# A change to a kernel

A Trainium2 kernel in Tile. Each change is traced through the code before it is run; then its result is given, and at the end why.

## The inputs

From the reference program:

~~~python
D_MODEL = 1024
BATCH = 1
SEQ = 256
DEPTH = 1
HEAD_DIM = 64
N_ATTN_HEADS = (D_MODEL // 2) // HEAD_DIM
ATTN_WIDTH = N_ATTN_HEADS * HEAD_DIM
MOBA_BLOCK = 256
MOBA_TOPK = 3
Q_CHUNK = 128
SGU_WIDTH = D_MODEL // 2
N_SGU_GROUPS = 8
SGU_GROUP_DIM = SGU_WIDTH // N_SGU_GROUPS
SGU_CHUNK = 128
D_FF = 4 * D_MODEL
N_MOD = 6
IN_WIDTH = 3 * ATTN_WIDTH + 2 * SGU_WIDTH + 2 * D_MODEL
EPS = 1e-6
_first_inputs = first_inputs
_narrow_inputs = first_inputs
DEPTH_2 = 2
GRID_W = 64
CTX_LEN = 256
MLA_HEADS = 8
Q_LORA = 256
KV_LORA = 128
QK_NOPE = 64
QK_ROPE = 32
V_HEAD = 64
QK_HEAD = QK_NOPE + QK_ROPE
ROPE_BASE = 10000.0
Q_BLOCK = 128
FNET_GROUPS = 4
FNET_GROUP_DIM = 64
FNET_C = FNET_GROUPS * FNET_GROUP_DIM
CONV_C = 256
CONV_W = 31
N_BRANCH = 3
PEER_HEADS = 8
N_KEYS = 128
N_EXPERTS = N_KEYS * N_KEYS
D_KEY = 128
PEER_TOPK = 16
PEER_CHUNK = 128
KV_IN = KV_LORA + QK_ROPE
REST_SPLITS = [Q_LORA, Q_LORA + FNET_C, Q_LORA + FNET_C + 2 * CONV_C]
def setup_inputs(seed=0):
    out = dict(first_inputs(seed))
    for name, value in second_inputs(seed + 1).items():
        if name != "x":
            out[name + "_2"] = value
    return out
def setup_inputs(seed=0):
    import zlib
    import numpy as np
    out = dict(_drawn_inputs(seed))
    spreads = {}
    factors = {'ctx_2': 8.0,
     'c_ctx_2': 8.0,
     'b_mod_2': 8.0,
     'g_norm1_2': 8.0,
     'g_ckv_2': 8.0,
     'w_ukv_2': 4.322,
     'g_cq_2': 8.0,
     'w_uq_2': 8.0,
     'g_qn_2': 8.0,
     'g_kn_2': 8.0,
     'b_dw_2': 8.0,
     'g_cln_2': 8.0,
     'b_cln_2': 8.0,
     'wb_attn_2': 4.219,
     'g_norm2_2': 8.0,
     'w_query_2': 3.843,
     'sub_keys_2': 3.848,
     'u_tab_2': 4.317,
     'v_tab_2': 3.868}
    for name, (base, spread) in spreads.items():
        noise = np.random.default_rng([zlib.crc32(name.encode()), seed]).standard_normal(out[name].shape)
        drawn = base * np.exp(spread * noise) if base else spread * noise
        out[name] = jnp.asarray(drawn.astype(out[name].dtype))
    for name, factor in factors.items():
        out[name] = (out[name] * factor).astype(out[name].dtype)
    return out
~~~

## The kernel

This version passes the check below. Parts that the changes do not touch are left out, as marked.

~~~python
import copy
from contextlib import contextmanager
import numpy as np
import concourse.bass as bass
import concourse.tile as tile
from concourse import mybir
F32 = mybir.dt.float32
FR = mybir.dt.float32r
BF = mybir.dt.bfloat16
HF = mybir.dt.float16
I32 = mybir.dt.int32
U32 = mybir.dt.uint32
AF = mybir.ActivationFunctionType
OP = mybir.AluOpType
AX = mybir.AxisListType
PSUM = bass.MemoryType.PSUM
D = 1024
T = 256
EPS = 1e-6
NEG = -1.0e30
NPICK = 128
# ... lines 22 to 37 stand in the diff
    return v.T
def _chunks(w, nk, cw):
    K, N = w.shape
    a = w.reshape(K // (128 * nk), nk, 128, N // cw, cw).transpose(3, 0, 2, 1, 4)
    return np.ascontiguousarray(a.reshape(N // cw, K // (128 * nk), 128, nk * cw))
def _dft():
    s = np.arange(256)
    ang = 2.0 * np.pi * ((s[:, None] * s[None, :]) % 256) / 256.0
    ct = np.cos(ang) / 16.0
    st = -np.sin(ang) / 16.0
    d = np.arange(64)
    a2 = 2.0 * np.pi * ((d[:, None] * d[None, :]) % 64) / 64.0
    bd = np.zeros((128, 256))
    for b in range(2):
        bd[b * 64:b * 64 + 64, b * 64:b * 64 + 64] = np.cos(a2) / 8.0
        bd[b * 64:b * 64 + 64, 128 + b * 64:128 + b * 64 + 64] = np.sin(a2) / 8.0
    tt = np.stack([ct, st], 1).reshape(2, 128, 2, 256).transpose(1, 0, 2, 3).reshape(128, 1024)
    return np.concatenate([bd, tt], 1)
def _rope():
    t = np.arange(256)
    row, col = t // 64, t % 64
    inv = (np.float32(10000.0) ** (-np.arange(0, 16, 2, dtype=np.float32) / np.float32(16))).astype(np.float32)
    ar = row[:, None].astype(np.float32) * inv
    ac = col[:, None].astype(np.float32) * inv
    ang = np.concatenate([ar, ar, ac, ac], 1).astype(np.float64)
    cos, sin = np.cos(ang), np.sin(ang)
# ... lines 64 to 77 left out
def _layout(inp):
    f = {k: np.asarray(v) for k, v in inp.items()}
    a = {"cst": _consts()}
    a["xT"] = np.ascontiguousarray(f["x"][0].T.reshape(8, 128, T).transpose(1, 0, 2).reshape(128, -1))
# ... lines 82 to 93 left out
    add("b_ada", _cols(f["b_ada"][0]))
# ... lines 95 to 127 left out
    for l in range(2):
# ... lines 129 to 133 left out
        a["w_ukv" + s] = _chunks(f["w_ukv_2"][l], 1, 512)
        a["w_uq" + s] = _chunks(f["w_uq_2"][l], 2, 384)
        a["wb_attn" + s] = _chunks(f["wb_attn_2"][l], 4, 256)
        a["wb_fc" + s] = np.ascontiguousarray(np.concatenate(
            [_chunks(f["wb_fnet_2"][l], 2, 256), _chunks(f["wb_conv_2"][l], 2, 256)], 3))
        a["w_out" + s] = _chunks(f["w_out_2"][l], 4, 256)
        a["w_query" + s] = _chunks(f["w_query_2"][l], 4, 256)
        sk = f["sub_keys_2"][l]
        k = np.zeros((128, 8, 256), np.float32)
        for p in range(2):
            k[p * 64:p * 64 + 64, :, p * 128:p * 128 + 128] = sk[:, p].transpose(2, 0, 1)
        a["keys" + s] = np.ascontiguousarray(k.reshape(128, 2, 1024).transpose(1, 0, 2))
        u = f["u_tab_2"][l]
        if l in GATHER:
            a["u" + s] = u
        a["uT" + s] = np.ascontiguousarray(
            u.reshape(128, 128, 8, 128).transpose(0, 3, 2, 1).reshape(128, 128, 1024))
        a["v" + s] = f["v_tab_2"][l]
    return a
class Net:
    def __init__(self, nc, tc, A, wp, cst, pp):
        self.nc, self.tc, self.A = nc, tc, A
        self.wp, self.cp, self.pp, self.sb = wp, cst, pp, None
        self.side = "left"
        self.roles = {"ps": (pp, "ps", 2), "pt": (pp, "pg", 1), "po": (pp, "ps", 2), "mods": (pp, "gacc", 1)}
# ... lines 159 to 201 stand in the diff
    def weave(self, a, b):
        wait, rate = self.weaving
        credit = 0.0
        for n, step in enumerate(a):
            yield step
            if n + 1 >= wait and b is not None and self.ready():
                credit += rate
                while credit >= 1.0 and b is not None:
                    credit -= 1.0
                    got = next(b, "end")
                    if got == "end":
                        b = None
                    else:
                        yield got
# ... lines 216 to 222 stand in the diff
            self.after(ins, self.mark)
    def after(self, ins, earlier):
        self.tc.add_manual_dep(ins.ins, earlier.name, mybir.DependencyInfo(
            mybir.DependencyClass.Sync, mybir.DependencyReason.DATA), reason="pace")
    def tile(self, shape, dt=F32, tag=None, bufs=1):
        return self.sb.tile(shape, dt, name=tag, tag=tag, bufs=bufs)
    @contextmanager
    def scope(self, name):
        old = self.sb
        with self.tc.tile_pool(name=name, bufs=1, side=self.side, reuse_waits="tile") as p:
            self.sb = p
            yield p
        self.sb = old
    @contextmanager
    def psum(self, name):
        with self.tc.tile_pool(name=name, bufs=1, space=PSUM, reuse_waits="tile") as p:
            yield p
    def ps(self, shape=(128, 512), role="ps"):
        p, tag, n = self.roles.get(role, self.roles["ps"])
        return p.tile(list(shape), F32, name=tag, tag=tag, bufs=n)
    def mt(self):
        return self.tile([128, 512], F32, tag="mt", bufs=self.mts)
    def col(self, name, i=0, n=1, rows=128):
        p, w = COLS[name]
        return self.cols[:rows, p + i:p + i + n]
    def setup(self):
        nc, A = self.nc, self.A
        self.cols = self.cp.tile([128, A["cols"].shape[1]], F32, name="cols")
        self.cst = self.cp.tile([128, C_N], F32, name="cst")
        nrow = A["rows"].shape[0]
        self.rows = self.cp.tile([128, nrow], F32, name="rows")
        self.xT = self.cp.tile([128, 8, T], F32, name="xT")
# ... lines 255 to 258 left out
        nc.scalar.dma_start(self.xT.rearrange("p a b -> p (a b)"), A["xT"])
        r = A["rows"]
        nc.scalar.dma_start(self.rows, bass.AP(tensor=r.tensor, offset=r.offset, ap=[[0, 128], [1, nrow]]))
# ... lines 262 to 271 left out
        nc.vector.tensor_tensor(self.eye32, self.bc(io[:, :32], 1, [128, 32, 32]),
                                self.bc(io[:, :32], 2, [128, 32, 32]), op=OP.is_equal)
    @staticmethod
    def bc(ap, axis, shape):
        v = ap.rearrange("p (o a) -> p o a", o=1) if axis == 1 else ap.rearrange("p (a o) -> p a o", o=1)
        return v.to_broadcast(shape)
    def wload(self, ap, n=1024):
        t = self.wp.tile([128, 1024], F32, name="w", tag="w", bufs=WB[0])
        self.nc.sync.dma_start(t[:, :n], ap)
        return t
    def wload_a(self, ap, n):
        if not self.ahead:
            return self.wload(ap, n)
        t = self.tile([128, 768], F32, tag="wa", bufs=2)
        self.nc.sync.dma_start(t[:, :n], ap)
        return t
    def wsplit(self, ap, n=1024, lo_eng=None):
        nc = self.nc
        w = self.wload(ap, n)
        hi = self.wp.tile([128, 1024], FR, name="wh", tag="wh", bufs=WB[1])
        lo = self.wp.tile([128, 1024], FR, name="wl", tag="wl", bufs=WB[2])
        self.step = nc.scalar.activation(hi[:, :n], w[:, :n], AF.Copy)
        self.turn += 1
        eng = lo_eng or (nc.gpsimd if self.low[self.turn % len(self.low)] == "P" else nc.vector)
        bg = self.ahead_mods
        bg["credit"] += bg["rate"]
        while bg["credit"] >= 1.0:
            bg["credit"] -= 1.0
            next(bg["steps"], None)
        eng.tensor_tensor(lo[:, :n], w[:, :n], hi[:, :n].bitcast(F32), op=OP.subtract)
        return hi, lo
    def mm3(self, out, a, b, start, stop):
        mm = self.nc.tensor.matmul
        mm(out, a[0], b[0], start=start, stop=False, skip_group_check=True)
        mm(out, a[0], b[1], start=False, stop=False, skip_group_check=True)
        mm(out, a[1], b[0], start=False, stop=stop, skip_group_check=True)
    def mm_feat(self, ps, ap, src, k0, nk, first, last, off=0, n=1024):
        hl = ap if isinstance(ap, tuple) else self.wsplit(ap, n)
        hv, lv = [z[:, off:off + nk * 256].rearrange("p (k c) -> p k c", k=nk) for z in hl]
        for j in range(2):
            s = slice(j * 128, j * 128 + 128)
            for k in range(nk):
                self.mm3(ps[:, j * 256:j * 256 + 256], (hv[:, k, s], lv[:, k, s]),
                         (src[0][:, k0 + k, :], src[1][:, k0 + k, :]), first and j == 0 and k == 0,
                         last and j == 1 and k == nk - 1)
    def proj_feat(self, w, src, nk):
        ps = self.ps()
        nb = w.shape[0]
        for b in range(nb):
            self.mm_feat(ps, w[b], src, b * nk, nk, b == 0, b == nb - 1)
            yield self.step
        return ps
    def proj_tok(self, w, hT):
        ps = self.ps()
        for b in range(2):
            hi, lo = self.wsplit(w[b])
            hv, lv = [z.rearrange("p (k c) -> p k c", k=4) for z in (hi, lo)]
# ... lines 329 to 333 left out
            yield self.step
        return ps
    def mods_start(self, name, cname, M):
# ... lines 337 to 339 left out
        nc.scalar.activation(ca[:, :, 0:M], self.col(cname, 0, 8 * M).rearrange("p (k m) -> p k m", m=M), AF.Silu)
    def mods(self, w, bias, ca, M, g):
        nc = self.nc
        out = self.cp.tile([128, M, 16], F32, name=f"mod_{bias}{g}")
        bp = COLS[bias][0]
        ps = self.ps(role="mods")
        for k in range(8):
            t = [self.wload(w[k, :, 2 * g + h, :]) for h in range(2)]
            for h in (1, 0):
                for i in range(2):
                    j = 2 * h + i
                    mul = nc.tensor.matmul(ps[32 * j:32 * j + 32, :], ca[:, k, :], t[h][:, i * 512:i * 512 + 512],
                                           start=(k == 0), stop=(k == 7), skip_group_check=True,
                                           tile_position=(0, 32 * j))
            yield None
        r = self.wp.tile([128, 1024], F32, name="w", tag="w", bufs=WB[0])[:, 0:512]
        nc.scalar.activation(r, ps, AF.Copy)
        p2 = self.ps(role="mods")
        for b in range(4):
            nc.tensor.transpose(p2[:, b * 128:b * 128 + 128], r[:, b * 128:b * 128 + 128], self.ident)
        pv = p2.rearrange("p (b j m) -> p j b m", b=4, j=4)
        bv = self.cols[:, bp + g * 16:bp + g * 16 + 16].rearrange("p (j b) -> p j b", j=4)
        for m in range(M):
            nc.vector.tensor_tensor(out[:, m, :].rearrange("p (j b) -> p j b", j=4), pv[:, :, :, m], bv, op=OP.add)
        self.M[bias, g] = out
    def vectors(self):
        for l, g in ((0, 0), ("a", 0), (0, 1), (0, 2), ("a", 1), ("a", 2), (1, 0), (1, 1), (1, 2)):
            if l == "a":
                yield from self.mods(self.A["w_ada"], "b_ada", self.ca["c"], 1, g)
            else:
                yield from self.mods(self.A[f"w_mod{l}"], f"b_mod{l}", self.ca["c2"], 2, g)
    def mod(self, l, g, m):
        key = ("b_ada" if l == "a" else f"b_mod{l}", g)
        while key not in self.M:
            yield next(self.ahead_mods["steps"])
        v = self.M[key][:, m, :]
        return v[:, 0:8], v[:, 8:16]
    def gs(self, scale, g):
        t = self.cp.tile([128, 8], F32, name="gs" + g)
        self.nc.vector.scalar_tensor_tensor(t, scale, 1.0, self.col(g, 0, 8), op0=OP.add, op1=OP.mult)
        return t
    def rsqrt(self, r, v, t):
        nc = self.nc
        nc.vector.tensor_scalar(r.bitcast(I32), v.bitcast(I32), -0.5, 1597463007.0, op0=OP.mult, op1=OP.add)
        for _ in range(3):
            nc.vector.tensor_tensor(t, r, r, op=OP.mult)
            nc.vector.scalar_tensor_tensor(t, t, -0.5, v, op0=OP.mult, op1=OP.mult)
            nc.vector.scalar_tensor_tensor(r, t, 1.5, r, op0=OP.add, op1=OP.mult)
    def rstd_b(self, x, nk, n):
        nc = self.nc
        ps = self.ps()
        for i in range(nk // 2):
            sq = self.mt().rearrange("p (a b) -> p a b", a=2)
            nc.scalar.activation(sq, x[:, 2 * i:2 * i + 2, :], AF.Square)
            for tt in range(2):
                for j in range(2):
                    nc.tensor.matmul(ps[:, tt:tt + 1], sq[:, j, tt * 128:tt * 128 + 128], self.ones[n][:, 0:1],
                                     start=(i + j + tt == 0), stop=(2 * i + j + tt == nk), skip_group_check=True)
        w = self.tile([128, 4, 2], F32, tag="rstd", bufs=2)
# ... lines 399 to 406 left out
    def split_tile(self, tag, nk, bufs=1):
# ... lines 408 to 425 left out
    def resid(self, x, ps, f, gate, xin=None):
        old = x[:, 2 * f:2 * f + 2, :]
        if xin is not None:
# ... lines 429 to 431 left out
        for j in range(2):
            k = 2 * f + j
            self.nc.vector.scalar_tensor_tensor(x[:, k, :], ps[:, j * 256:j * 256 + 256], gate[:, k:k + 1],
# ... lines 435 to 443 left out
    def block1(self):
        with self.scope("b1m"):
            yield from self.block1_mix(self.xT)
    def block1_mix(self, x):
        nc, A = self.nc, self.A
        shift, scale = yield from self.mod("a", 0, 0)
        hT = self.norm_mod(x, self.gs(scale, "g_mix"), shift)
        W = A["w_in"]
# ... lines 452 to 466 left out
        for c in range(4):
            pg = yield from self.proj_feat(W[14 + c], hT, 4)
            sg = self.mt()
            nc.scalar.activation(sg, pg, AF.Sigmoid)
# ... lines 471 to 480 left out
        gate = (yield from self.mod("a", 1, 0))[0]
# ... lines 482 to 489 left out
        for c in range(4):
            self.resid(x, (yield from self.proj_feat(A["w_out"][c], m, 4)), c, gate, A["xT"])
    def block1_ffn(self):
        with self.scope("b1f"), self.psum("acc") as pool:
            yield from self._block1_ffn(self.xT, pool)
    def _block1_ffn(self, x, pool):
        nc, A = self.nc, self.A
        shift = (yield from self.mod("a", 1, 0))[1]
        scale, gate = yield from self.mod("a", 2, 0)
        hT = self.norm_mod(x, self.gs(scale, "g_ffn"), shift)
        acc = pool.tile([128, 8, T], F32, name="acc")
        ps = yield from self.proj_feat(A["w_ff1"][0], hT, 4)
        for i in range(16):
# ... lines 503 to 509 left out
            for j in range(2):
# ... lines 511 to 515 left out
                yield self.step
        self.add_acc(x, acc, gate)
# ... lines 518 to 535 left out
    def attn1(self, qk, v, oT):
# ... lines 537 to 550 left out
        for h in range(8):
# ... lines 552 to 560 left out
            vc, r = slice(h * 64, h * 64 + 64), slice(h % 2 * 64, h % 2 * 64 + 64)
            nc.tensor.matmul(po[r, :], v[:, 0, vc], pT[:, 0:256], start=True, stop=False, skip_group_check=True)
            nc.tensor.matmul(po[r, 128:256], v[:, 1, vc], pT[:, 256:384], start=False, stop=True,
# ... lines 564 to 576 left out
    def sgu(self, u, vs, yT):
# ... lines 578 to 585 left out
        for e in range(2):
            nc.scalar.dma_start(bs[e * 64:e * 64 + 64], bass.AP(
                tensor=b.tensor, offset=b.offset + e * 128, ap=[[0, 64], [256, 4], [1, 128]]))
        gr = self.flat(sg[:, 6:8, :])
        g = A["g_sgu"]
        nc.scalar.dma_start(gr, bass.AP(tensor=g.tensor, offset=g.offset, ap=[[0, 128], [1, 512]]))
# ... lines 592 to 636 left out
    def head_rstd(self, ps, w, ws, st, extra):
# ... lines 638 to 641 left out
        if extra is not None:
            nc.vector.tensor_scalar(st, st, extra, None, op0=OP.add)
        self.rstd_of(st, 96)
    def latent(self, l, kps, qps):
# ... lines 646 to 648 left out
        for tt in range(2):
# ... lines 650 to 652 left out
            if qps is not None:
# ... lines 654 to 657 left out
        if qps is not None:
# ... lines 659 to 662 left out
        cT = self.tile([128, 3 if qps is not None else 1, T], F32, tag="cnT")
        for f in range(3 if qps is not None else 1):
# ... lines 665 to 670 left out
    def four_keys(self, l, lat, rope, hh, kT, v):
# ... lines 672 to 675 left out
        for tt in range(2):
            yield None
            k96 = self.tile([128, 4, 96], F32, tag="k96", bufs=self.dbl)
# ... lines 679 to 694 left out
    def four_queries(self, l, lat, rope, hh, qT):
# ... lines 696 to 699 left out
        for tt in range(2):
            yield None
            q96 = self.tile([128, 4, 96], F32, tag="k96", bufs=self.dbl)
# ... lines 703 to 716 left out
    def heads_T(self, src, dst, t0, g):
# ... lines 718 to 720 left out
        self.nc.vector.tensor_scalar(dst[0:96, :, t0:t0 + 128], pt[0:96].rearrange("p (h t) -> p h t", h=4), g,
                                     None, op0=OP.mult)
    def attend(self, qT, keys, oT, hh):
        nc = self.nc
        nk = 2 * len(keys)
        for p2 in range(2):
            hp = 2 * hh + p2
            po_t = self.ps((128, T), "po")
            for e in range(2):
# ... lines 730 to 732 left out
                for qt in range(2):
                    ps = self.ps((128, nk * 128), "sc")
                    for i, (kT, _) in enumerate(keys):
# ... lines 736 to 745 left out
                for b in range(nk):
                    nc.tensor.matmul(po_t[r, :], keys[b // 2][1][:, b % 2, h, :], pT[:, b, :], start=(b == 0),
# ... lines 748 to 751 left out
    def fourier(self, zf, fT):
# ... lines 753 to 755 left out
        ab = [self.mt().rearrange("p (a b) -> p a b", a=2) for _ in range(2)]
# ... lines 757 to 762 left out
        ps = self.ps()
# ... lines 764 to 795 left out
    def keys_only(self, l, x, m, kc, vc):
        with self.scope("keys"):
            shift, scale = yield from self.mod(l, 0, m)
# ... lines 799 to 803 left out
            for hh in range(2):
                yield from self.four_keys(l, lat, None, hh, kc[:, 4 * hh:4 * hh + 4, :], vc[:, :, 4 * hh:4 * hh + 4, :])
    def mixer(self, l, x, m, given, own, xin=None):
        with self.scope("mix"):
            yield from self._mixer(l, x, m, given, own, xin)
    def _mixer(self, l, x, m, given, own, xin):
        nc, A, s = self.nc, self.A, str(l)
        shift, scale = yield from self.mod(l, 0, m)
        hT = self.norm_mod(x, self.gs(scale, "g_norm1" + s), shift)
        W = A["w_in" + s]
# ... lines 814 to 833 left out
        m32 = x if xin is not None else self.tile([128, 8, T], F32, tag="m32")
        oT = self.split_tile("o", 4)
        def attention():
            kc, vc = given()
            for hh in range(2):
                hs = slice(4 * hh, 4 * hh + 4)
                qT = self.tile([128, 4, T], F32, tag="q4", bufs=self.hbufs)
                if own:
                    kx = self.tile([128, 4, T], F32, tag="k4", bufs=self.hbufs)
                    vx = self.tile([128, 2, 4, 64], F32, tag="v4", bufs=self.hbufs)
                    keys = [(kc[:, hs, :], vc[:, :, hs, :]), (kx, vx)]
                else:
                    keys = [(kc[:, hs, :], vc[:, :, hs, :])]
                yield from self.four_keys(l, lat, rope, hh, *keys[-1])
                yield from self.four_queries(l, lat, rope, hh, qT)
                yield from self.attend(qT, keys, oT, hh)
        def branches():
            for c in range(4):
                self.act_pair(sig, c, (yield from self.proj_feat(W[5 + c], hT, 4)), AF.Sigmoid)
            for g in range(2):
# ... lines 854 to 858 left out
                for c in range(4):
# ... lines 860 to 869 left out
                    yield self.step
        yield from self.weave(branches(), attention())
        gate = (yield from self.mod(l, 1, m))[0]
# ... lines 873 to 880 left out
        for c in range(4):
            self.resid(x, (yield from self.proj_feat(A["w_out" + s][c], mT, 4)), c, gate, xin)
# ... lines 883 to 890 left out
    def route(self, l, hT, outs):
# ... lines 892 to 895 left out
        keys = []
        for i in range(2):
            t = self.tile([128, 1024], F32, tag="keys", bufs=2)
            nc.sync.dma_start(t, A["keys" + s][i])
            keys.append(t.rearrange("p (h n) -> p h n", h=4))
        cand = self.tile([128, 8, NCAND], F32, tag="cand")
        nc.vector.memset(cand, -3.0e38)
        for tt in range(2):
            v16 = self.tile([128, 8, 2, 16], F32, tag="v16")
            i16 = self.tile([128, 8, 2, 16], U32, tag="i16")
            for hp in range(4):
                yield None
                ps = self.ps()
                for e in range(2):
                    h = 2 * hp + e
                    nc.tensor.matmul(ps[:, e * 256:e * 256 + 256], q[:, h, tt * 128:tt * 128 + 128],
                                     keys[h // 4][:, h % 4, :], start=True, stop=True, skip_group_check=True)
# ... lines 913 to 947 left out
            i12, gate = outs[tt]
# ... lines 949 to 958 left out
            nc.vector.tensor_tensor(gate, best, best[:, :, 0:1].to_broadcast([128, 8, 16]), op=OP.subtract)
            nc.scalar.activation(gate, gate, AF.Exp)
            nc.vector.tensor_reduce(gst[:, 0, :], gate, axis=AX.X, op=OP.add)
            nc.vector.reciprocal(gst[:, 1, :], gst[:, 0, :])
            nc.vector.tensor_tensor(gate, gate, self.bc(gst[:, 1, :], 2, [128, 8, 16]), op=OP.mult)
    def routes(self, keep):
        return [(self.tile([128, 2, 128], F32, tag="i12", bufs=2),
                 keep.tile([128, 8, 16], F32, name="gate", tag="gate", bufs=2)) for _ in range(2)]
    def gather_route(self, l, x, m):
        nc, A, s = self.nc, self.A, str(l)
        keep = self.sb
        eidi = [self.tile([128, 128], I32, tag="eidi", bufs=2) for _ in range(2)]
        eidT = [self.tile([128, 128], I32, tag="eidT", bufs=2) for _ in range(2)]
        ht = [self.tile([128, 1024], F32, tag="htok", bufs=2) for _ in range(2)]
        with self.scope("route"):
            routes = self.routes(keep)
            shift = (yield from self.mod(l, 1, m))[1]
            scale = (yield from self.mod(l, 2, m))[0]
            hT = self.norm_mod(x, self.gs(scale, "g_norm2" + s), shift)
            for tt in range(2):
                for f in range(2):
                    ps = self.ps()
                    for k in range(4):
                        for i in range(2):
                            nc.tensor.matmul(ps[:, k * 128:k * 128 + 128],
# ... lines 984 to 990 stand in the diff
                eid = self.tile([128, 128], F32, tag="eid")
                nc.vector.scalar_tensor_tensor(eid, i12[:, 0, :], 128.0, i12[:, 1, :], op0=OP.mult, op1=OP.add)
                nc.vector.tensor_copy(eidi[tt], eid)
                pe = self.ps((128, 128))
                self.transpose_into(pe, eid)
                nc.vector.tensor_copy(eidT[tt], pe)
        return [(eidi[tt], eidT[tt], ht[tt], routes[tt][1].rearrange("p h k -> p (h k)")) for tt in range(2)]
    def fetch(self, tab, idx):
        t = self.tile([128, 1024], F32, tag="ug", bufs=4)
        f = self.nc.gpsimd.indirect_dma_start(
            out=t, out_offset=None, in_=tab, in_offset=bass.IndirectOffsetOnAxis(ap=idx, axis=0))
        self.behind(f)
        return t, f.ins
    def gather(self, s, x, gcol, picks):
        nc, A = self.nc, self.A
        for tt in range(2):
            eidi, eidT, ht, gate = picks[tt]
            sc = self.tile([128, 128], F32, tag="sdot")
            for k in range(128):
                ut, _ = self.fetch(A["u" + s], eidi[:, k:k + 1])
                j = self.tile([128, 512], F32, tag="gz", bufs=2).bitcast(BF)
                nc.vector.scalar_tensor_tensor(j, ut, 1.0, ht, op0=OP.mult, op1=OP.mult,
                                               accum_out=sc[:, k:k + 1])
                yield None
            act = self.tile([128, 128], F32, tag="act")
            nc.scalar.activation(act, sc, AF.Gelu_apprx_tanh)
            nc.vector.tensor_tensor(act, act, gate, op=OP.mult)
            if VSUM[tt]:
                for k in range(128):
                    vt, _ = self.fetch(A["v" + s], eidi[:, k:k + 1])
# ... lines 1021 to 1040 left out
            for q in range(2):
                ga = self.ps()
                for b in range(4):
                    Z = self.tile([128, 2, 8, 32], F32, tag="gz", bufs=2)
                    for e in range(2):
                        t0 = q * 64 + e * 32 + b * 8
                        nc.vector.tensor_tensor(Z[:, e], self.eye32[:, b * 8:b * 8 + 8, :],
                                                self.bc(actT[:, t0:t0 + 8], 2, [128, 8, 32]), op=OP.mult)
# ... lines 1049 to 1059 left out
                                                       vt[e][0][:, n * 512:n * 512 + 512], start=(mm == 0),
                                                       stop=(mm == 31), skip_group_check=True, tile_position=(0, c))
                                if e == 0:
                                    self.after(mul, vt[1][1])
                        yield None
                g = self.tile([128, 512], F32, tag="gz", bufs=2)
                nc.scalar.activation(g, ga, AF.Copy)
                ps = self.ps()
                for c in range(4):
                    self.transpose_into(ps[:, c * 128:c * 128 + 128], g[:, c * 128:c * 128 + 128])
                for c in range(4):
                    for n in range(2):
                        k = 4 * n + c
                        xs = x[:, k, tt * 128 + q * 64:tt * 128 + q * 64 + 64]
                        nc.vector.scalar_tensor_tensor(xs, ps[:, c * 128 + n * 64:c * 128 + n * 64 + 64],
                                                       gcol[:, k:k + 1], xs, op0=OP.mult, op1=OP.add)
    def peer_dense(self, l, x, m, ahead, units):
        nc, A, s = self.nc, self.A, str(l)
        with self.scope("peerd"):
            iT = self.tile([128, 2, T], HF, tag="iT")
            gp = self.tile([128, 2, T], HF, tag="gp")
            hT = self.split_tile("h", 8)
            shift = (yield from self.mod(l, 1, m))[1]
            scale, gcol = yield from self.mod(l, 2, m)
            with self.scope("early") as early:
                pre = [early.tile([128, 16, T], F32, name="G", tag="G", bufs=units[0]) for _ in range(ahead)]
# ... lines 1086 to 1092 stand in the diff
                        ts = slice(tt * 128, tt * 128 + 128)
                        i12, gate = routes[tt]
                        pt = self.ps((128, 384))
                        for p in range(2):
                            self.transpose_into(pt[:, p * 128:p * 128 + 128], i12[:, p, :])
                        self.transpose_into(pt[:, 256:384], gate.rearrange("p h k -> p (h k)"))
                        for p in range(2):
                            nc.vector.tensor_copy(iT[:, p, ts], pt[:, p * 128:p * 128 + 128])
                        nc.vector.tensor_scalar(gT[:, ts], pt[:, 256:384], GSCALE, None, op0=OP.mult)
                        nc.vector.tensor_copy(gp[:, 0, ts], gT[:, ts])
                        nc.vector.tensor_tensor(gp[:, 1, ts], gT[:, ts], gp[:, 0, ts], op=OP.subtract)
                with self.scope("dense") as late:
                    yield from self.dense(s, hT, iT, gp, pre, (early, late), units, x, gcol)
    def dense(self, s, hT, iT, gp, pre, pools, units, x, gcol):
        nc, A = self.nc, self.A
        NI, TB, TG, NP = 32, 8, 16, 64
        iota = self.tile([128, 128, TB], HF, tag="iotaT")
        nc.vector.tensor_copy(iota, self.bc(self.cst[:, C_IOTA:C_IOTA + 128], 2, [128, 128, TB]))
        free = [[8 * (j + 1) for j in range(len(pre))] + [0] * (units[0] - len(pre)), [0] * units[1]]
        home, start = [], []
        for u in range(8):
            w = 1 if u < 2 or not free[0] or min(free[1]) < min(free[0]) else 0
            at = free[w].index(min(free[w]))
            home.append(w)
            if u % 2 == 0:
                start.append(max(0, 8 * u - 16))
            start[-1] = max(start[-1], free[w][at])
            free[w][at] = 8 * (u + 1)
        G = []
        def gate_rows(q, t0, n):
            if t0 == 0:
                for u in range(2 * q, 2 * q + 2):
                    G.append(pools[home[u]].tile([128, 16, T], F32, name="G", tag="G", bufs=units[home[u]]))
            isl = slice(q * NI, q * NI + NI)
            for u in range(t0, t0 + n, TG):
                ps = self.ps(role="pt")
                for v in range(u, u + TG, TB):
                    ohB = self.tile([128, 128, TB], HF, tag="ohB", bufs=2)
                    ohA = self.tile([128, NI, TB], HF, tag="ohA", bufs=2)
                    A2 = self.tile([128, 2, NI, TB], HF, tag="A2", bufs=2)
                    ts = slice(v, v + TB)
                    nc.vector.tensor_tensor(ohB, iota, self.bc(iT[:, 1, ts], 1, [128, 128, TB]), op=OP.is_equal)
                    nc.vector.tensor_tensor(ohA, iota[:, isl], self.bc(iT[:, 0, ts], 1, [128, NI, TB]),
                                            op=OP.is_equal)
                    for i in range(2):
                        nc.vector.tensor_tensor(A2[:, i], ohA, self.bc(gp[:, i, ts], 1, [128, NI, TB]), op=OP.mult)
                    for j in range(TB):
                        o = (v - u + j) * NI
                        for i in range(2):
                            nc.tensor.matmul(ps[:, o:o + NI], ohB[:, :, j], A2[:, i, :, j], start=(i == 0),
                                             stop=(i == 1), skip_group_check=True)
                pv = ps.rearrange("p (t h i) -> p h i t", h=2, i=16)
                for h in range(2):
                    nc.scalar.activation(G[2 * q + h][:, :, u:u + TG], pv[:, h], AF.Copy, scale=1.0 / GSCALE)
        def scores(j, a, role):
            ps = self.ps(role=role)
            for e in range(2):
                hi, lo = self.wsplit(A["uT" + s][2 * j + e])
                for k in range(8):
                    ks = slice(k * 128, k * 128 + 128)
                    self.mm3(ps[:, e * 256:e * 256 + 256], (hi[:, ks], lo[:, ks]), (hT[0][:, k, :], hT[1][:, k, :]),
                             e == 0 and k == 0, e == 1 and k == 7)
                yield self.step
            nc.scalar.activation(a, ps, AF.Gelu_apprx_tanh)
        def weights(j, a):
            i = 2 * j
            nc.vector.tensor_tensor(a, a, self.flat(G[i // 16][:, i % 16:i % 16 + 2, :]), op=OP.mult)
            wh = self.tile([128, 512], FR, tag="dh", bufs=2)
            wl = self.tile([128, 512], FR, tag="dl", bufs=2)
            self.split_from(wh, wl, a)
            return wh, wl
        def outputs(j, wh, wl):
            for e in range(2):
                i = 2 * j + e
                hi, lo = self.wsplit(A["v" + s][i * 128:i * 128 + 128, :], lo_eng=nc.gpsimd)
                es = slice(e * 256, e * 256 + 256)
                for d in range(8):
                    ds = slice(d * 128, d * 128 + 128)
# ... lines 1171 to 1187 stand in the diff
                yield from scores(j, made[j], "ps")
        with self.psum("acc") as pool:
            acc = pool.tile([128, 8, T], F32, name="acc")
            yield from score_of(0)
            for j in range(NP):
                w = weights(j, made[j])
                yield from score_of(j + 1)
                yield from outputs(j, *w)
                for q in range(1, 4):
                    n = 16 * q - start[q]
                    if start[q] <= j < 16 * q:
                        gate_rows(q, (j - start[q]) * (T // n), T // n)
            self.add_acc(x, acc, gcol)
    def dump(self, name, t):
# ... lines 1202 to 1284 stand in the diff
    def store(self):
        nc, A = self.nc, self.A
        for tt in range(2):
            o = self.tile([128, 1024], F32, tag="out", bufs=2)
            for f in range(2):
                ps = self.ps()
                for k in range(4):
                    self.transpose_into(ps[:, k * 128:k * 128 + 128],
                                        self.xT[:, 4 * f + k, tt * 128:tt * 128 + 128])
                nc.scalar.activation(o[:, f * 512:f * 512 + 512], ps, AF.Copy)
            nc.sync.dma_start(A["out"][tt * 128:tt * 128 + 128, :], o)
def build(nc, tc, A):
    with tc.tile_pool(name="cst", bufs=1) as cst, tc.tile_pool(name="wp", bufs=1) as wp, \
            tc.tile_pool(name="pp", bufs=1, space=PSUM) as pp:
        Net(nc, tc, A, wp, cst, pp).run()
def kernel(**inputs):
    import concourse.bacc as _bacc
    import concourse.tile as _tile
    from concourse.bass_utils import run_bass_kernel_spmd as _run
    a = _layout(inputs)
    nc = _bacc.Bacc("TRN2", target_bir_lowering=False, num_devices=1)
    arrays, A = {}, {}
    for name, arr in a.items():
        arrays[f"in_{name}_dram"] = arr
        A[name] = nc.dram_tensor(f"in_{name}_dram", arr.shape, mybir.dt.from_np(arr.dtype),
                                 kind="ExternalInput").ap()
    A["out"] = nc.dram_tensor("out_0_dram", (T, D), F32, kind="ExternalOutput").ap()
# ... lines 1312 to 1315 left out
~~~

## The check

Each version is built for the chip and then run in the instruction-level simulator with its race detector on. The run must end, and the outputs must be finite and agree with the reference within bounds. A version can fail by a data race, a semaphore race, a deadlock, NaN or inf, wrong values, a read of memory that it has not written, or a refusal by the build. The simulator fills memory that was never written with NaN and refuses most reads of bytes that still belong to an earlier tile. Tile gives a tile its slot at its first write; tiles of one tag take their slots in the order in which the code first writes them, while other ready work may be reordered; a deadlock over slots is found when the kernel is built. The race detector takes semaphore waits and drains, with what follows from them, as order. Queue order serves between TensorE's matmuls and transposes, except in the row-tile case below; on another engine it does not order a compute instruction's write after an earlier compute instruction's read, whatever the distance. It also counts as data races, when nothing orders them, two engines on one PSUM bank and 32-partition quadrant, reads included; two matmuls from different row tiles of one tiling mode into one bank and quadrant; and two Pool instructions in which different Q7 cores both read or both write the same 16 partitions, the cores being counted from each operand's start partition. A wait on an engine's compute instruction covers its earlier compute instructions. Most reads of SBUF or PSUM bytes last written under another tensor's name are refused, padding included.

## Change 1, to the kernel above

~~~diff
--- before.py
+++ after.py
@@ -22,16 +22,17 @@
 NCAND = 112
 GSCALE = 2.0 ** 15
 GATHER = (0,)
-PACE = ((1, 1, 1), (1, 2, 1.4), (1, 1, 1.0), (1, 1.3, 1.0), (1, 1, 0.8))
-LOW = (("P", "V"), "VP", "V", "V", "VP", "V")
+PACE = {"b1": (1.3, 1.3), "ffn": (1.8, 1.8), "mix0": (0.75, 0.75), "route0": (1.0, 1.0), "gate0": (1.0, 1.0),
+        "pre0": (1.0, 1.0), "out0": (1.0, 1.0), "mix1": (1.36, 1.36)}
+LOW = {"cmix": "V", "croute": "P", "keys": "V", "b1": "V", "b1r": "P", "ffn": "VP", "mix0": "VP", "route0": "VP",
+       "gate0": "P", "pre0": "P", "out0": "VP", "mix1": "V", "route1": "V", "gate1": "P", "pre1": "P", "out1": "V"}
 MIX = ((1, 2, 1, 1), (0, 4, 1, 2))
-MODS = (0.4, 0.1, 0.3)
+MODS = (0.53, 0.13, 0.51)
 WB = (4, 3, 2)
 WEAVE = ((99, 1.0), (0, 99.0), (99, 1.0))
-VSUM = (0, 1)
-RANK = (0, 0, 0)
-SHARE = ((0.3, 1.0), (0.5, 1.2))
-MTS = (3, 2)
+VSUM = (0, 0)
+SHARE = ((0.3, 1.32), (0.8, 2))
+MTS = (3, 2, 4)
 DENSE = ((2, (2, 2, 1)), (4, (4, 2, 1)))
 def _cols(v):
     v = np.asarray(v).reshape(-1, 128)
@@ -159,43 +160,37 @@
         self.step, self.mark, self.mts = None, None, 4
         self.M, self.ca, self.cpqs = {}, {}, 1
         self.steps, self.past, self.dbl = None, set(), 2
-        self.rank, self.credit = 0, 0.0
+        self.phase = None
         self.low, self.turn, self.ahead, self.hbufs = "V", 0, 0, 1
         self.weaving, self.ready = WEAVE[0], lambda: True
     def view(self, side):
         v = copy.copy(self)
         v.side = side
         return v
-    def ranked(self, steps):
-        if not self.rank:
-            return next(steps, "end")
-        with self.tc.high_priority(offset=self.rank):
-            return next(steps, "end")
+    def enter(self, phase):
+        self.phase, self.low = phase, LOW[phase]
     def advance(self):
-        got = self.ranked(self.steps)
+        got = next(self.steps, "end")
         if isinstance(got, str):
             self.past.add(got)
         return got
-    def between(self, work, side, word):
+    def between(self, work, side, word, share):
+        credit = 0.0
         while word not in side.past:
-            got = side.advance()
-            self.credit += SHARE[len(side.past) % 2][got is None]
-            while self.credit >= 1.0:
-                self.credit -= 1.0
-                if self.ranked(work) == "end":
+            credit += share[side.advance() is None]
+            while credit >= 1.0:
+                credit -= 1.0
+                if next(work, "end") == "end":
                     return
     def until(self, word):
         while word not in self.past:
             self.advance()
-    def alongside(self, lead, side, rate):
+    def alongside(self, lead, side):
         credit = 0.0
-        while True:
-            step = self.ranked(lead)
-            if step == "end":
-                return
+        for step in lead:
             if step is not None:
                 side.mark = step.ins
-            credit += rate[min(len(side.past), len(rate) - 1)]
+            credit += PACE[self.phase][step is None]
             while credit >= 1.0:
                 credit -= 1.0
                 side.advance()
@@ -216,7 +211,7 @@
         if b is not None:
             yield from b
     def alone(self, lead):
-        while self.ranked(lead) != "end":
+        for _ in lead:
             pass
     def behind(self, ins):
         if self.mark is not None:
@@ -984,7 +979,6 @@
                                              hT[i][:, 4 * f + k, tt * 128:tt * 128 + 128].bitcast(F32),
                                              self.ident, start=(i == 0), stop=(i == 1), skip_group_check=True)
                     nc.scalar.activation(ht[tt][:, f * 512:f * 512 + 512], ps, AF.Copy)
-            self.rank = RANK[0]
             yield from self.route(l, hT, routes)
             for tt in range(2):
                 i12 = routes[tt][0]
@@ -1086,7 +1080,6 @@
                 with self.scope("route") as rp:
                     self.norm_mod(x, self.gs(scale, "g_norm2" + s), shift, hT)
                     routes = self.routes(rp)
-                    self.rank = RANK[1]
                     yield from self.route(l, hT, routes)
                     gT = self.tile([128, T], F32, tag="gT")
                     for tt in range(2):
@@ -1171,17 +1164,18 @@
                     self.mm3(acc[:, d, :], (hi[:, ds], lo[:, ds]), (wh[:, es], wl[:, es]),
                              i == 0 and d % 2 == 0, i == 127 and d % 2 == 1)
                 yield self.step
-        gate_rows(0, 0, T)
-        yield None
-        self.rank = 0
+        self.enter("gate" + s)
+        for t0 in range(0, T, 64):
+            gate_rows(0, t0, 64)
+            yield None
         made = {}
-        low, self.low = self.low, "P"
+        self.enter("pre" + s)
         with self.psum("pre") as pool:
             self.roles["pre"] = (pool, "pre", 2)
             for j in range(8 * len(pre)):
                 made[j] = self.flat(pre[j // 8])[:, j % 8 * 512:j % 8 * 512 + 512]
                 yield from scores(j, made[j], "pre")
-        self.low = low
+        self.enter("out" + s)
         def score_of(j):
             if j < NP and j not in made:
                 made[j] = self.tile([128, 512], F32, tag="da", bufs=units[2])
@@ -1202,83 +1196,89 @@
         if "dbg_" + name in self.A:
             self.nc.sync.dma_start(self.A["dbg_" + name], t.rearrange("p a b -> p (a b)"))
     def context(self, pool, kc, vc):
-        self.rank = RANK[2]
         self.roles = {"ps": (pool, "psc", 2), "pt": (pool, "ptc", 1), "po": (pool, "poc", 1)}
+        self.enter("cmix")
         yield from self.mixer(0, self.cT, 1, lambda: (kc, vc), False, self.A["cT"])
         yield "mixed"
         self.dump("c1", self.cT)
+        self.roles = {"ps": (self.pp, "gacc", 1)}
         with self.scope("peer"):
+            self.enter("croute")
             picks = yield from self.gather_route(0, self.cT, 1)
             yield "routed"
-            self.roles = {"ps": (self.pp, "gacc", 1)}
-            self.rank = 0
             gcol = (yield from self.mod(0, 2, 1))[1]
             with self.scope("gather"):
                 yield from self.gather("0", self.cT, gcol, picks)
         self.dump("c2", self.cT)
+        self.enter("keys")
         with self.scope("kv1") as p:
             self.vc1 = p.tile([128, 2, 8, 64], F32, name="vc1")
             yield from self.keys_only(1, self.cT, 1, self.cT, self.vc1)
             yield "keys"
+    def first(self):
+        yield from self.block1()
+        self.mts = 4
+        yield from self.mod("a", 2, 0)
+        self.roles["mods"] = (self.pp, "pg", 1)
+        self.enter("ffn")
+        self.ahead_mods["rate"] = MODS[1]
+        yield from self.block1_ffn()
     def run(self):
         self.setup()
         self.mods_start("2", "c2", 2)
         self.mods_start("1", "c", 1)
         self.ahead_mods = {"steps": self.vectors(), "credit": 0.0, "rate": 0.0}
         c = self.view("right")
-        c.mts, c.dbl = 3, 1
-        main = dict(self.roles)
+        c.dbl = 1
+        self.enter("b1")
         with self.scope("kv0") as kp:
             kc, vc = kp.tile([128, 8, T], F32, name="kc0"), kp.tile([128, 2, 8, 64], F32, name="vc0")
+            work = self.first()
             with self.psum("pc") as pool:
                 c.steps = c.context(pool, kc, vc)
                 self.alone(c.mod(0, 0, 1))
                 self.ahead_mods["rate"] = MODS[0]
-                self.low, c.low = LOW[0]
-                self.mts, c.mts = MTS
-                work = self.block1()
-                self.between(work, c, "routed")
-                self.alongside(work, c, PACE[0])
-                c.until("routed")
-            self.low, self.mts = LOW[1], 4
-            self.alone(self.mod("a", 2, 0))
-            self.roles["mods"] = main["mods"] = (self.pp, "pg", 1)
-            self.ahead_mods["rate"] = MODS[1]
-            work = self.block1_ffn()
-            self.between(work, c, "routed")
-            self.alongside(work, c, PACE[1])
+                self.mts, c.mts = MTS[:2]
+                self.between(work, c, "mixed", SHARE[0])
+                self.alone(self.mod("a", 2, 0))
+                self.ahead_mods["rate"] = 0.0
+            self.low = LOW["b1r"]
+            c.mts = MTS[2]
+            self.between(work, c, "routed", SHARE[1])
+            self.alongside(work, c)
             self.alone(self.mod(1, 0, 0))
             self.ahead_mods["rate"] = 0.0
             self.dump("x0", self.xT)
             with self.psum("pa") as pool:
+                main = dict(self.roles)
                 self.roles.update(sc=(pool, "sc", 2), pt=(pool, "ptx", 1), po=(pool, "po", 1))
                 self.ahead, self.mts, self.hbufs, self.dbl = MIX[0]
                 self.weaving = WEAVE[1]
-                self.low = LOW[2]
-                self.alongside(self.mixer(0, self.xT, 0, lambda: (kc, vc), True), c, PACE[2])
+                self.enter("mix0")
+                self.alongside(self.mixer(0, self.xT, 0, lambda: (kc, vc), True), c)
             self.dump("x1", self.xT)
-        self.low = LOW[3]
         self.mts, self.dbl = 4, 2
         self.roles = main
-        self.alongside(self.peer_dense(0, self.xT, 0, *DENSE[0]), c, PACE[3])
+        self.enter("route0")
+        self.alongside(self.peer_dense(0, self.xT, 0, *DENSE[0]), c)
         self.dump("x2", self.xT)
         self.roles = dict(main)
         with self.psum("pa") as pool:
             self.roles.update(sc=(pool, "sc", 2), pt=(pool, "ptx", 1), po=(pool, "po", 1))
             self.ahead, self.mts, self.hbufs, self.dbl = MIX[1]
             self.weaving, self.ready = WEAVE[2], lambda: "keys" in c.past
-            self.low = LOW[4]
+            self.enter("mix1")
             self.ahead_mods["rate"] = MODS[2]
             def given():
                 c.until("keys")
                 return self.cT, c.vc1
-            self.alongside(self.mixer(1, self.xT, 0, given, True), c, PACE[4])
+            self.alongside(self.mixer(1, self.xT, 0, given, True), c)
         self.dump("x3", self.xT)
         self.alone(self.mod(1, 2, 0))
         self.ahead_mods["rate"] = 0.0
         c.until("end")
         self.roles = main
-        self.low = LOW[5]
+        self.enter("route1")
         self.alone(self.peer_dense(1, self.xT, 0, *DENSE[1]))
         with self.scope("out"):
             self.store()
~~~

### Trace

1. Hunks in order.
 - Constants: PACE and LOW become dicts keyed by phase; MODS is (0.53, 0.13, 0.51); VSUM (0, 0); SHARE and MTS change; RANK goes.
 - Net: `phase` replaces `rank`; `enter` is added; `between` takes a share and a local credit; `alongside` and `alone` become plain loops.
 - gather_route and peer_dense drop their rank lines.
 - dense: gate rows come in four calls of 64 tokens, with phases gate, pre and out.
 - context: `self.roles = {"ps": (self.pp, "gacc", 1)}` moves from after "routed" to after "mixed".
 - `first()` joins block1 and block1_ffn and sets the role "mods" to tag "pg".
 - run: pool "pc" now closes at "mixed"; the mods rate is set to 0.0 before the routing of the context.

2. Names. PACE is read in `alongside` as `PACE[self.phase][step is None]`. The phases current there are b1 or ffn, mix0, route0, gate0, pre0, out0 and mix1, and all eight are keys. LOW is read by `enter` with cmix, croute, keys, ffn, mix0, route0, gate0/1, pre0/1, out0/1, mix1 and route1, and directly with "b1r"; the initial `self.enter("b1")` is a key too. All are present. `view` copies the object, so the phase of `c` is separate. No missing key.

3. Dense gate rows. `for t0 in range(0, T, 64): gate_rows(0, t0, 64)`: t0 = 0, 64, 128, 192. Only t0 = 0 appends the G tiles; each call walks u in steps of TG = 16, so 64 is a whole number of trips. The last call covers tokens 192 to 255. The bytes written match the single call of 256. Closed.

4. VSUM (0, 0). For tt = 1, gather now takes the route that tt = 0 took, with `ga = self.ps()` and the tag "gz". Same tags and same index forms with tt = 1; `xs` then starts at column 128. No new operand kind.

5. PSUM space. pp holds ps 2, pg 1, gacc 1: four banks. pc holds psc 2, ptc 1, poc 1: four banks. block1_ffn opens "acc", [128, 8, 256] fp32 = 8 KiB, four banks. Does "acc" meet "pc"? It would if `first()` reached block1_ffn before "mixed". SHARE[0] gives the work 0.3 per weight step and 1.32 per None step; the count of yields needs omitted lines, so this stays unsettled. If it stays within block1, "acc" opens after "pc" closes.

6. The bank gacc after "mixed". Who holds it? The mods generator: `"mods": (pp, "gacc", 1)` in the main roles, with `ps = self.ps(role="mods")` and eight k trips, each ending in `yield None`. The order of vectors() is (0,0), (a,0), (0,1), (0,2), (a,1), (a,2), (1,0), and so on. run calls `self.alone(self.mod("a", 2, 0))`, which loops `yield next(self.ahead_mods["steps"])` until the key is in M.

7. The last `next` of that loop, by hand. It resumes after the k = 7 yield of (a,2): copy r, transposes into p2, the adds, `self.M[bias, g] = out`, return. vectors() does not yield there; it goes straight to (1,0), allocates `ps` on gacc, loads two w tiles, issues the four k = 0 matmuls and only then yields. So gacc is held by (1,0) with seven trips still to be issued and its reader `nc.scalar.activation(r, ps, AF.Copy)` still ahead. If the rate 0.53 had already carried the generator beyond (a,2), the loop does nothing, yet each pause of the generator lies inside some mods call, so an accumulator is open in any case. It ends only after 72 trips; at 0.53 that needs well over a hundred weight splits, more than the context mixer and block1 appear to have.

8. Then `self.ahead_mods["rate"] = 0.0`. From here no wsplit advances the generator, until `first()` sets MODS[1] = 0.13 on entering ffn, or until `self.alone(self.mod(1, 0, 0))` after `alongside`.

9. What `c` issues next. `between(work, c, "routed", SHARE[1])` resumes context after "mixed": roles hold only "ps" on gacc, one buffer, and every other role falls back to it through `self.roles.get(role, self.roles["ps"])`. gather_route asks for mod(0,1) and mod(0,2), both earlier than (a,2), hence ready. norm_mod then needs its statistics; `rstd_b` does `ps = self.ps()`, a gacc tile, whose first matmul comes in the code after the first matmul of (1,0) and before its k = 1. The ht blocks use the same tag.

10. Is this a wait forever, or can the scheduler issue the k = 1 to 7 matmuls first? The slot of (1,0) is freed only after its copy to r, which needs all eight trips. The trips need `self.wload(w[k, ...])`, tag "w", four slots, first written in code order. In front of them in code order stand the weight loads of the routing: the query projection of `c` (w_query, four chunks of two halves of 1024 by `_chunks(..., 4, 256)`; its call is in the omitted lines of route).

11. Ring count for those loads. Each wsplit takes one w, one wh and one wl; wl has WB[2] = 2 buffers. Its slot is freed by the matmuls that read it. Those read hT, which waits for the norm, which waits for gacc. The first two splits fill wl; the third cannot write lo, so its w tile stays; with the fourth, fifth and sixth loads all four w slots are held. Further splits of block1 queue behind in the same tags. The w loads of mods k = 1 are later still, so they never get a slot.

12. Could ffn start early enough to put trips k = 1 to 7 before the query projection? The norm is issued in the first advance after "mixed". At 0.13 one trip needs about eight splits in ffn, seven trips more than fifty. The eight query splits buy the work about 0.8 step each. No; the trips come after.

13. How did the code before avoid this? There `c` routed on psc until "routed", and gacc came to `c` only in gather, whose first `ga` follows 128 fetch yields. The new placement removes that separation.

14. A way out: (1,0) sitting in pg. roles["mods"] changes to pg only after `yield from self.mod("a", 2, 0)` in first(), and the tile is chosen when mods begins. Unless ffn began before "mixed" and a further mods call had started, the open tile is on gacc. If ffn did begin that early, step 5 gives a pool refusal instead: 4 + 4 + 4 banks against eight.

15. Weighing. Names, gate rows and VSUM close. The fault met first is the cycle over slots: gacc is held by a half-issued modulation sum, the norm of the context waits for it, and the remaining weight loads of that sum wait behind splits that need the norm. It stands on the code order within a tag and is expected when the build schedules. The omitted call of w_query and the unseen yield counts leave some doubt; the bank refusal of step 5 ranks second. Forecast: a deadlock found at build.

Verdict before the run: it deadlocks (chance of passing: 14 in 100).

### Result

The version deadlocked.

~~~text
DeadlockException: Deadlock detected!
Tile gsg_norm20_11144 (needed by I-11145, InstTensorScalarPtr from kernel.py::374) is waiting for a slot of tag 'gsg_norm20' (without tag= or offset=, a tile's tag is its name) of pool 'cst' (bufs=1); all of that tag's slots are held by gsg_norm20_4494.
Tile gsg_norm11_27540 (needed by I-27541, InstTensorScalarPtr from kernel.py::374) is waiting for a slot of tag 'gsg_norm11' (without tag= or offset=, a tile's tag is its name) of pool 'cst' (bufs=1); all of that tag's slots are held by gsg_norm11_25135.
Tile gacc_4496 (needed by I-4499, InstMatmult from kernel.py::391) is waiting for a slot of tag 'gacc' (without tag= or offset=, a tile's tag is its name) of pool 'pp' (bufs=1); all of that tag's slots are held by gacc_4069.
Tile wl_4699 (needed by I-4701, InstTensorTensor from kernel.py::296) is waiting for a slot of tag 'wl' (without tag= or offset=, a tile's tag is its name) of pool 'wp' (bufs=2); all of that tag's slots are held by wl_4608, wl_4638.
Tile w_4901 (needed by I-4902, InstDMACopy from kernel.py::275) is waiting for a slot of tag 'w' (without tag= or offset=, a tile's tag is its name) of pool 'wp' (bufs=4); all of that tag's slots are held by w_4696, w_4752, w_4813, w_4869.
Tile wh_4754 (needed by I-4756, InstActivation from kernel.py::288) is waiting for a slot of tag 'wh' (without tag= or offset=, a tile's tag is its name) of pool 'wp' (bufs=3); all of that tag's slots are held by wh_4607, wh_4637, wh_4698.
If the tiles on a line above must be live at the same time, raise bufs= for their tag or give some of them another tag.
  line 1312, in kernel: with _tile.TileContext(nc, schedule_with_timeline_sim=True) as tc:
~~~

## Trying a fix

Steps 7 and 10 name it: `gacc_4069` is a modulation sum left open when the rate becomes 0.0, and `gacc_4496`, right after `gsg_norm20_4494`, is the routing norm. `w_4901` and `wl_4699` are step 11's rings. The repair here closes every open sum before its bank changes user.

~~~diff
--- before.py
+++ after.py
@@ -161,5 +161,5 @@
         self.M, self.ca, self.cpqs = {}, {}, 1
         self.steps, self.past, self.dbl = None, set(), 2
-        self.phase = None
+        self.phase, self.summing = None, False
         self.low, self.turn, self.ahead, self.hbufs = "V", 0, 0, 1
         self.weaving, self.ready = WEAVE[0], lambda: True
@@ -214,4 +214,7 @@
         for _ in lead:
             pass
+    def settle(self):
+        while self.summing:
+            next(self.ahead_mods["steps"])
     def behind(self, ins):
         if self.mark is not None:
@@ -338,4 +341,5 @@
         out = self.cp.tile([128, M, 16], F32, name=f"mod_{bias}{g}")
         bp = COLS[bias][0]
+        self.summing = True
         ps = self.ps(role="mods")
         for k in range(8):
@@ -358,4 +362,6 @@
             nc.vector.tensor_tensor(out[:, m, :].rearrange("p (j b) -> p j b", j=4), pv[:, :, :, m], bv, op=OP.add)
         self.M[bias, g] = out
+        self.summing = False
+        yield None
     def vectors(self):
         for l, g in ((0, 0), ("a", 0), (0, 1), (0, 2), ("a", 1), ("a", 2), (1, 0), (1, 1), (1, 2)):
@@ -1242,4 +1248,5 @@
                 self.between(work, c, "mixed", SHARE[0])
                 self.alone(self.mod("a", 2, 0))
+                self.settle()
                 self.ahead_mods["rate"] = 0.0
             self.low = LOW["b1r"]
@@ -1248,4 +1255,5 @@
             self.alongside(work, c)
             self.alone(self.mod(1, 0, 0))
+            self.settle()
             self.ahead_mods["rate"] = 0.0
             self.dump("x0", self.xT)
~~~

The pause after `self.M[bias, g] = out` lets the generator rest with no accumulator open, and `settle` finishes a started sum before the context takes gacc, and again before the dense gates take pg. Bank totals stay as they were. Nine extra pauses shift the interleaving slightly. The main doubt is whether the left-out lines of `route` and `rstd_b` hold two accumulators at once on the single gacc buffer; a pass is more likely than not. Chance of passing: 74 in 100.

The patched version passed the check.

The patched version passed; it was not run on a chip. The run bears out the cause and the patch cures the fault, with nothing of the change taken back. It gives up some background spreading: a sum still open at either `self.settle()` is issued there in one go. No run tested the second `self.settle()` alone, so the need for it is not proven. The forecast's "Nine extra pauses" fits the nine calls that `vectors` lists.

## Why change 1 failed

By the rule stated with the check, tiles of one tag are first written in code order, and a one-buffer tag serves nobody else until its tile's last reader. Here the sum's remaining loads come later in the code than the rival's loads in the same `w` ring. Those fill the ring and free it only after the rival has had the bank, so neither can go on. Before the change, the context routed on `psc`, with its norm off `gacc`.

On a chip. The build stops while the instructions are being ordered, so no program exists and nothing reaches a chip.

The trace in hindsight. The forecast was right. Steps 7 to 11 decided it, and the slot count of step 11 matches the message: two `wl`, four `w`, the seventh load waiting. Step 7's main branch, "with seven trips still to be issued", is likely wrong, and so are step 9's "before its k = 1" and the "k = 1" of steps 10 to 12, with step 12's count of seven trips. From 4069 to 4494 are 425 ids, while one trip and a few tiles take some tens. The sum was likely opened earlier by `wsplit` credits, with several trips already issued; step 7's alternative covers this. Step 7's split total and step 9's norm internals rested on left-out lines. Step 5's bank refusal did not occur; the patched version keeps that pool structure and passes.

To carry over. When a change hands a one-buffer PSUM tag to another user and stops a background generator, check that the generator is paused with no tile of that tag open, including after the pull that completes the last wanted result.
